# A change to a kernel

A Trainium2 kernel in raw Bass. Each change is traced through the code before it is run; then its result is given, and at the end why.

## The inputs

From the reference program:

~~~python
D_MODEL = 2048
BATCH = 1
SEQ = 256
DEPTH = 1
GLA_W = 3 * D_MODEL // 8
MLSTM_W = 3 * D_MODEL // 8
SGU_W = D_MODEL - GLA_W - MLSTM_W
GLA_HEADS = 4
GLA_DV = GLA_W // GLA_HEADS
GLA_DK = GLA_DV // 2
GLA_GATE_RANK = 16
GLA_GATE_TAU = 16.0
MLSTM_HEADS = 4
MLSTM_DV = MLSTM_W // MLSTM_HEADS
MLSTM_DK = MLSTM_DV // 2
CONV_WIDTH = 4
SGU_GROUPS = 4
SGU_CH = SGU_W // SGU_GROUPS
SGU_BLOCK = 128
REC_CHUNK = 64
D_FF = -(-8 * D_MODEL // 768) * 256
EPS = 1e-6
kernel_name = "hymba_style_gla_mlstm_gmlp_hybrid"
_drawn_inputs = setup_inputs
def setup_inputs(seed: int = 0) -> dict:
    key = jax.random.key(seed)
    ks = jax.random.split(key, 20)
    L, D = DEPTH, D_MODEL
    nrm = lambda k, shape, scale: jax.random.normal(k, shape, jnp.float32) * scale
    p = sum(_proj_sizes())
    gk = GLA_HEADS * GLA_DK
    mk = MLSTM_HEADS * MLSTM_DK
    return {
        "x": nrm(ks[0], (BATCH, SEQ, D), 1.0),
        "norm_mix": 1.0 + nrm(ks[1], (L, D), 0.1),
        "w_in": nrm(ks[2], (L, D, p), D ** -0.5),
        "gla_a2": nrm(ks[3], (L, GLA_GATE_RANK, gk), GLA_GATE_RANK ** -0.5),
        "gla_ab": nrm(ks[4], (L, gk), 0.1),
        "gla_norm": 1.0 + nrm(ks[5], (L, GLA_W), 0.1),
        "ml_conv": nrm(ks[6], (L, CONV_WIDTH, 2 * mk), CONV_WIDTH ** -0.5),
        "ml_ib": nrm(ks[7], (L, MLSTM_HEADS), 0.1),
        "ml_fb": 3.0 + 3.0 * jax.random.uniform(ks[8], (L, MLSTM_HEADS), jnp.float32),
        "ml_norm": 1.0 + nrm(ks[9], (L, MLSTM_W), 0.1),
        "sgu_ln_g": 1.0 + nrm(ks[10], (L, SGU_W), 0.1),
        "sgu_ln_b": nrm(ks[11], (L, SGU_W), 0.1),
        "sgu_w": nrm(ks[12], (L, SGU_GROUPS, SGU_BLOCK, SGU_BLOCK), SGU_BLOCK ** -0.5),
        "sgu_b": 1.0 + nrm(ks[13], (L, SGU_GROUPS, SGU_BLOCK), 0.1),
        "w_out": nrm(ks[14], (L, D, D), D ** -0.5),
        "norm_ffn": 1.0 + nrm(ks[15], (L, D), 0.1),
        "w_gu": nrm(ks[16], (L, D, 2 * D_FF), D ** -0.5),
        "w_down": nrm(ks[17], (L, D_FF, D), D_FF ** -0.5),
        "norm_final": 1.0 + nrm(ks[18], (D,), 0.1),
    }
def setup_inputs(seed=0):
    import zlib
    import numpy as np
    out = dict(_drawn_inputs(seed))
    spreads = {}
    factors = {'gla_ab': 3.929, 'ml_ib': 64.0, 'sgu_ln_b': 2.737}
    for name, (base, spread) in spreads.items():
        noise = np.random.default_rng([zlib.crc32(name.encode()), seed]).standard_normal(out[name].shape)
        drawn = base * np.exp(spread * noise) if base else spread * noise
        out[name] = __import__('jax').numpy.asarray(drawn.astype(out[name].dtype))
    for name, factor in factors.items():
        out[name] = (out[name] * factor).astype(out[name].dtype)
    return out
~~~

## The kernel

This version passes the check below. Parts that the changes do not touch are left out, as marked.

~~~python
from contextlib import ExitStack
import concourse.bass as bass
from concourse import mybir
F32 = mybir.dt.float32
F32R = mybir.dt.float32r
I8 = mybir.dt.int8
ALU = mybir.AluOpType
ACT = mybir.ActivationFunctionType
AX_X = mybir.AxisListType.X
P = 128
D = 2048
T = 256
NB = T // P
H = 4
DV = 192
DK = 96
AW = H * DV
CW = D - 2 * AW
RANK = 16
TAU = 16.0
FF = 5632
EPS = 1e-6
KC = D // P
FC = FF // P
GW = 512
# ... lines 26 to 30 left out
MQ, MK, MV, MO, MI, MF = 2320, 2704, 3088, 3856, 4624, 4628
SU, SV = 4632, 5144
IN_GROUPS = [(GQ, GW, 0), (GW, GW, GW), (2048, 272, 2048), (1024, GW, 1024), (1536, GW, 1536),
             (MQ, GW, MQ), (MQ + GW, GW, MQ + GW), (MO + GW, 264, MO + GW),
             (SV, GW, 0), (SU, GW, MQ), (MQ + 1024, GW, MQ + 1024), (MO, GW, MO)]
TOKW = 4632
UPG = KC // UC
UPD = FC // UC
NG_IN, NG_OUT, NG_FF, NG_DN = len(IN_GROUPS), D // GW, FF // GW, D // GW
# ... lines 40 to 47 left out
V_DN = FF_BASE + FF_SLOTS * NG_FF
MIX_A, MIX_C, MIX_B = [0, 1, 2], [6, 7], [3, 4, 5]
LEVEL_AT, AT_O_A, AT_OT_A = 38, 70, 82
AT_IF, AT_RAW, AT_AM, AT_MB = 66, 74, 78, 87
CONV_AT = [79, 84, 88, 93]
AT_V, AT_U, AT_LN, AT_MIXED, AT_OT_C = 76, 87, (83, 85), 88, 93
AT_TANH, AT_SC, AT_O_B, AT_OT_B, AT_MO = 95, 96, 99, 103, 100
MIXED_A, MIXED_C, MIXED_B = 6, 10, 16
WARM, WARM_X, WARM_W = 8, 4, 5
X_AHEAD = {0: (0,), 2: (1,), 4: (2, 3)}
LAST = 3
OUT_ORDER = [(n, k) for n in (0, 1) for k in MIX_A + MIX_C] + [(n, k) for n in (0, 1) for k in MIX_B] \
    + [(n, k) for n in (2, 3) for k in range(UPG)]
OUT_DONE = [U_OUT + max(i for i, (m, _k) in enumerate(OUT_ORDER) if m == n) + 1 for n in range(NG_OUT)]
SUMMED = 9
def down_order():
    out, q, v = [], U_DN, V_DN
    odd = [1, 3, 5, 7, 9, 11, 13, 15, 17, 19]
    for half in range(2):
        lead = odd[:2] if half == 0 else []
        between = odd[len(lead):len(lead) + SUMMED - 1]
        rest = sorted(set(range(UPD)) - set(range(0, 2 * SUMMED, 2)) - set(lead) - set(between))
        groups = [("pair", k) for k in lead]
        for i in range(SUMMED):
            groups.append(("seven", 2 * i))
            if i < SUMMED - 1:
                groups.append(("pair", between[i]))
        alone = (2, LAST)[half]
        groups += [("pair", k) for k in rest[:-alone]]
        groups += [("left", k) for k in rest[-alone:]] + [("right", k) for k in rest[-alone:]]
        for kind, k in groups:
            out.append((kind, half, k, q, v))
            q += 2 if kind in ("pair", "seven") else 1
            v += {"pair": 2, "seven": 4}.get(kind, 1)
    return out, v
DOWN, V_END = down_order()
SLOT_OF = {}
for _kind, _half, _k, _q, _v in DOWN:
    SLOT_OF[_q] = _v
    if _kind in ("pair", "seven"):
        SLOT_OF[_q + 1] = _v + 1
LAST_SEVEN = [max(i for i, d in enumerate(DOWN) if d[0] == "seven" and d[1] == h) for h in range(2)]
FIRST_RIGHT = [i for i, d in enumerate(DOWN) if d[1] == 1][0]
SPLIT = [(0, 5), (5, 7), (7, SUMMED)]
SPLIT_AT = [1, 5, 9]
OUT_AT = [112, 116, 123]
OUT_T_AT = [111, 115, 122]
def hybrid_layer(nc, x, norm_mix, w_in, gla_a2, gla_ab, gla_norm, ml_conv, ml_ib, ml_fb, ml_norm,
                 sgu_ln_g, sgu_ln_b, sgu_w, sgu_b, w_out, norm_ffn, w_gu, w_down, norm_final, out):
    ctx = ExitStack()
    with ctx:
        def sb(name, shape, dt=F32, where=None, align=32):
            return (where or ctx).enter_context(nc.sbuf_tensor(name, shape, dt, align_bytes=align))
        sems = {}
        def sem(name):
# ... lines 103 to 108 stand in the diff
        ss_x, ms_x, rs_x = stat[:, 0:2], stat[:, 2:4], stat[:, 4:6]
        ss_h, ms_h, rs_h = stat[:, 6:14], stat[:, 14:16], stat[:, 16:18]
        half_rs_h, half_rs2_h = stat[:, 18:20], stat[:, 20:22]
        ss_f, ms_f, rs_f = stat[:, 22:30], stat[:, 30:32], stat[:, 32:34]
        ss_a, ms_a, rs_a = stat[:, 34:42], stat[:, 42:50], stat[:, 50:58]
        minus_half = stat[:, 58:66]
        bn_c = stat[:, 66:78]
        mv_c = stat[:, 78:82]
        rs_c = stat[:, 82:84]
        tot_h, tot_f = stat[:, 84:86], stat[:, 86:88]
        stat_b = sb("stat_b", [P, 80])
        aT = stat_b[:, 0:8]
        mT = stat_b[:, 8:16]
        maxT = stat_b[:, 16:24]
        em = stat_b[:, 24:32]
        den = stat_b[:, 32:40]
        rden = stat_b[:, 40:48]
        ss_b, ms_b, rs_b, fac_b = stat_b[:, 48:56], stat_b[:, 56:64], stat_b[:, 64:72], stat_b[:, 72:80]
        raw = sb("raw", [P, R, UC * GW], align=1024)
        w_hi = sb("w_hi", [P, R, UC * GW], F32R)
        w_lo = sb("w_lo", [P, R, UC * GW], F32R)
        wide = ExitStack()
        hT_hi = sb("hT_hi", [P, KC, T], F32R, wide)
        hT_lo = sb("hT_lo", [P, KC, T], F32R, wide)
        wide.close()
# ... lines 134 to 139 stand in the diff
        ff_sum = sb("ff_sum", [P, 2, UC, GW])
# ... lines 141 to 146 stand in the diff
        tok = sb("tok", [P, NB, TOKW], where=early)
        qT = sb("qT", [DK, H, T], where=early)
        kT = sb("kT", [DK, H, T], where=early)
        cum = sb("cum", [DK, H, T], where=early)
        gwork = sb("gwork", [DK, 2080 + H * T], where=early)
        scA = sb("scA", [P, H, T], where=early)
        scB = sb("scB", [P, H, P], where=early)
        levels = sb("levels", [P, 8, P], I8, early)
        gates = sb("gates", [H, 6, T], where=early)
        cols96 = sb("cols96", [DK, 36], where=early)
        ib_fb = sb("ib_fb", [H, 2], where=early)
        a2 = sb("a2", [RANK, H * DK], where=early)
        ga1T = sb("ga1T", [RANK, T], where=early)
        ones = sb("ones", [P, T], where=early)
        mixT_rows = scA[:, 0, :]
        early.close()
        late = ExitStack()
        actT_hi = sb("actT_hi", [P, FC, T], F32R, late, align=1024)
        actT_lo = sb("actT_lo", [P, FC, T], F32R, late, align=1024)
        gate_s = sb("gate_s", [P, NB, GW], where=late)
        act_tok = sb("act_tok", [P, NB, GW], where=late)
        s_lo = sb("s_lo", [P, SUMMED, 2, P], F32R, late, align=512)
        up_s = sb("up_s", [P, NB, GW], where=late)
        late.close()
# ... lines 171 to 180 stand in the diff
        rowsB = mixT_rows[0:H + 32, P:P + DK]
        x1f = x1[:, :, :].rearrange("p b n -> p (b n)")
        gn_row, mn_row = x1f[:, 0:AW], x1f[:, AW:2 * AW]
        lng_row, lnb_row = x1f[:, 1536:2048], x1f[:, 2048:2560]
        sguw = x1f[:, 2560:3072].rearrange("p (g s) -> p g s", g=H)
        sguT = x1f[:, 3072:3584].rearrange("p (g s) -> p g s", g=H)
        g_dif = gwork[:, 0:H * T]
        g_q = gwork[:, H * T:H * T + H * T // 2]
        g_tmp = gwork[:, H * T:2 * H * T]
        g_k = gwork[:, 2080:2080 + H * T]
        PAD = T + 4
        def a21(t, g0, g1):
            return t[:, 0:4 * SUMMED, :].rearrange("p (g c) t -> p g c t", c=4)[:, g0:g1, 0, P:2 * P]
        def summands(g0, g1):
            return ((s_hi[:, g0:g1, 0:2, :], s_lo[:, g0:g1, :, :], s_32[:, g0:g1, :, :]),
                    (s_hi[:, g0:g1, 2, :], a21(actT_hi, g0, g1), a21(actT_hi32, g0, g1)),
                    (s_hi[:, g0:g1, 3, :], a21(actT_lo, g0, g1), a21(actT_lo32, g0, g1)))
        def gl_u(b):
            return tok[:, b, GG:GG + GW]
        def gl_v(b):
            return tok[:, b, GV:GV + GW]
# ... lines 202 to 206 left out
        mx = ctx.enter_context(nc.psum_tensor("mx", [P, 4, GW], F32))
        loaded = [sem(f"w_loaded{s}") for s in range(R)]
        hi_ready, lo_ready, unit_used = sem("w_hi_ready"), sem("w_lo_ready"), sem("unit_used")
        def weights(w, row0, c0, width):
            return w[row0:row0 + UC * P, bass.ds(c0, width)].rearrange("(k p) n -> p k n", p=P)
        block = ctx.enter_context(nc.Block())
        @block.sync
        def _(sp):
            def load(w, u, slot, row0, c0, width, first=False):
                if not first:
                    sp.wait_ge(lo_ready, u - R + 1)
                sp.dma_start(raw[:, slot, 0:UC * width].rearrange("p (k n) -> p k n", k=UC),
                             weights(w, row0, c0, width)).then_inc(loaded[slot], 16)
            sp.dma_start(rowsN[:, :], norm_mix.rearrange("(c p) -> c p", p=P)).then_inc(sem("norm_loaded"), 16)
            for u in range(U_OUT):
                for q in X_AHEAD.get(u, ()):
                    for b in range(NB):
                        sp.dma_start(xin[:, b, q * GW:(q + 1) * GW],
                                     x[b * P:(b + 1) * P, q * GW:(q + 1) * GW]).then_inc(sem(f"x_loaded{b}{q}"), 16)
                c0, width, _at = IN_GROUPS[u // UPG]
                load(w_in, u, u % R, (u % UPG) * UC * P, c0, width, first=u < R)
# ... lines 228 to 248 left out
            for kind, half, k, q, _v in DOWN:
                if kind in ("pair", "seven"):
# ... lines 251 to 254 left out
            for b in range(NB):
                for q in range(4):
                    sp.wait_ge(sem(f"y{b}_ready"), q + 1)
                    sp.dma_start(out[b * P:(b + 1) * P, q * GW:(q + 1) * GW],
                                 x1[:, b, q * GW:(q + 1) * GW]).then_inc(sem("y_stored"), 16)
            sp.wait_ge(sem("y_stored"), 16 * 4 * NB)
        @block.gpsimd
        def _(pool):
# ... lines 263 to 267 left out
            def rsqrt_mean(dst, tmp, total, n, eps, done):
                link(pool.tensor_scalar(tmp, total, 1.0 / n, eps, ALU.mult, ALU.add))
                pool.tensor_tensor(dst, tmp, minus_half[:, 0:dst.shape[1]], ALU.pow).then_inc(done, 1)
            link(pool.memset(ident[:, :], 0.0))
            pool.affine_select(out=ident[:, :], in_=ident[:, :], compare_op=ALU.not_equal, fill=1.0, base=0,
# ... lines 273 to 275 left out
            for dst, src in ((rowsA[0:KC, :], norm_ffn.rearrange("(c p) -> c p", p=P)), (rowsA[KC:KC + H, :], sgu_b),
                             (rowsB[0:H, :], gla_ab.rearrange("(h d) -> h d", d=DK)),
                             (rowsB[H:H + 32, :], ml_conv.rearrange("j (g d) -> (j g) d", d=DK))):
                pool.dma_start(dst, src).then_inc(sem("rows_loaded"), 16)
            pool.dma_start(sguw, sgu_w.rearrange("g t s -> t g s")).then_inc(sem("sguw_loaded"), 16)
            for dst, src in ((a2[:, :], gla_a2), (ib_fb[:, 0:1], ml_ib.rearrange("(h a) -> h a", a=1)),
# ... lines 282 to 284 left out
                pool.dma_start(dst, src).then_inc(sem("small_loaded"), 16)
            pool.memset(ones[:, :], 1.0).then_inc(sem("consts"), 1)
            pool.wait_ge(sem("x_squared"), NB)
            rsqrt_mean(rs_x, ms_x, ss_x, D, EPS, sem("rs_x_ready"))
# ... lines 289 to 321 left out
            for b in range(NB):
                pool.dma_start(x1[:, b, :], x[b * P:(b + 1) * P, :]).then_inc(sem("x_again"), 16)
            pool.wait_ge(sem("tot_h_ready"), 1)
            rsqrt_mean(rs_h, ms_h, tot_h, D, EPS, sem("rs_h_ready"))
            pool.wait_ge(sem("residual_added"), 2 * NG_OUT)
            for b in range(NB):
                pool.dma_start(x1_kept[b * P:(b + 1) * P, :], x1[:, b, :]).then_inc(sem("x1_stored"), 16)
# ... lines 329 to 331 left out
            for b in range(NB):
                pool.dma_start(x1[:, b, :], x1_kept[b * P:(b + 1) * P, :]).then_inc(sem("x1_back"), 16)
            pool.dma_start(nf_row[:, :], norm_final.partition_broadcast(P)).then_inc(sem("nf_loaded"), 16)
            for b in range(NB):
                pool.wait_ge(sem("tot_f_ready"), b + 1)
                rsqrt_mean(rs_f[:, b:b + 1], ms_f[:, b:b + 1], tot_f[:, b:b + 1], D, EPS, sem("rs_f_ready"))
        @block.scalar
        def _(act):
            act.wait_ge(sem("ident_ready"), 1)
            act.activation(stat[:, 88:89], ident[:, 0:1], ACT.Copy).then_inc(sem("table_warm"), 1)
# ... lines 342 to 347 left out
            def transposed_high(bank, c, dst, scale, done):
                for i in range(2):
                    act.activation(dst[:, c + i, :], mx[:, bank, i * T:(i + 1) * T], ACT.Copy, scale=scale(c + i))\
                       .then_inc(done, 1)
            def mix_high(batch, bank, c):
                act.wait_ge(sem("mixT_psum"), batch + 1)
                transposed_high(bank, c, mixT_hi, lambda _c: 0.5, sem("mix_hi"))
            def evacuate(g):
                _c0, width, at = IN_GROUPS[g]
                act.wait_ge(unit_used, (g + 1) * UPG)
                if g == 0:
                    act.wait_ge(sem("rs_x_ready"), 1)
                    act.wait_ge(sem("hT_lo_ready"), KC)
# ... lines 361 to 364 left out
                for b in range(NB):
                    act.activation(tok[:, b, at:at + width], acc[:, (g % 2) * 2 + b, 0:width], ACT.Copy,
# ... lines 367 to 371 left out
            def squares(start, v0, ss, done):
                act.wait_ge(start, 1)
                for b in range(NB):
                    for h in range(H):
                        act.activation(tok[:, b, v0 + h * DV:v0 + (h + 1) * DV],
                                       mx[:, 2 * b + h // 2, (h % 2) * DV:(h % 2 + 1) * DV], ACT.Square,
                                       accum_out=ss[:, b * H + h:b * H + h + 1]).then_inc(done, 1)
            def out_squares(n):
                for b in range(NB):
                    act.wait_ge(sem("residual_added"), 2 * n + b + 1)
                    act.activation(scA[:, 0:2, :].rearrange("p h t -> p (h t)"), x1[:, b, n * GW:(n + 1) * GW],
# ... lines 383 to 385 left out
            def out_high(n):
                act.wait_ge(sem("x1T_psum"), n + 1)
                for i in range(2):
                    transposed_high((n % 2) * 2 + i, 4 * n + 2 * i, hT_hi, lambda c: cols[:, KC + c:KC + c + 1],
                                    sem("h2T_hi_ready"))
            act.wait_ge(sem("cols_ready"), 1)
            for b in range(KC // 2):
# ... lines 393 to 395 left out
            for u in range(UPG, U_FF):
# ... lines 397 to 400 left out
                if u in (8, 9):
                    b = u - 8
                    act.activation(junk, xin[:, b, :], ACT.Square, accum_out=ss_x[:, b:b + 1])\
# ... lines 404 to 420 left out
                if u == 45:
                    act.wait_ge(sem("in_out"), 2 * 5)
                    act.wait_ge(sem("gla_qk_psum"), 1)
                    for b in range(NB):
                        act.activation(tok[:, b, 0:AW], tok[:, b, GG:GG + AW], ACT.Tanh, scale=0.5)\
# ... lines 426 to 449 left out
                for at, n_in, buf, col, name in ((AT_V, 18, gl_v, 0, "v"), (AT_U, 20, gl_u, MQ, "u")):
                    if u == at:
# ... lines 452 to 455 left out
                        for b in range(NB):
                            act.activation(buf(b), tok[:, b, col:col + GW], ACT.Square)\
# ... lines 458 to 465 left out
                if u == AT_MO:
                    act.wait_ge(sem("in_out"), 2 * NG_IN)
                    act.wait_ge(sem("mixT_psum"), 5)
                    for b in range(NB):
                        act.activation(tok[:, b, MQ:MQ + AW], tok[:, b, MO:MO + AW], ACT.Tanh, scale=0.5)\
# ... lines 471 to 484 left out
            def gate_tanh(used, gates_read=None):
# ... lines 486 to 488 left out
                for b in range(NB):
                    act.activation(gate_s[:, b, :], acc[:, b, :], ACT.Tanh, scale=half_rs_h[:, b:b + 1])\
                       .then_inc(sem("gate_tanh"), 1)
            def act_high(groups, c):
                act.wait_ge(sem("actT_psum"), groups)
                act.activation(actT_hi[:, bass.ds(c, 4), :].rearrange("p c t -> p (c t)"),
# ... lines 495 to 508 left out
            def ff_high(j, i, v, c0=0):
                act.wait_ge(loaded[i % R], j * (16 * 2 * UPG // R) + 16 * ((U_FF + i) // R + 1))
                act.wait_ge(unit_used, j * FF_SLOTS + (FF_BASE + v - R + 1))
                act.activation(w_hi[:, v % R, c0:UC * GW], raw[:, i % R, c0:UC * GW], ACT.Copy).then_inc(hi_ready, 1)
# ... lines 513 to 517 left out
            def gate_up(j):
                for kind, k, i, v in FF_ORDER:
                    if kind == "up" and k == 4:
                        act.wait_ge(unit_used, j * FF_SLOTS + (FF_BASE + 12))
                        act.wait_ge(lo_ready, j * FF_SLOTS + (FF_BASE + 13))
                        act.activation(ff_sum[:, 0, 0, :], mx[:, 2, :], ACT.Copy).then_inc(sem("p1_kept"), 1)
                    ff_high(j, i, v)
                    if kind == "seven":
                        ff_high(j, i + 1, v + 1, GW)
                        ff_sum_high(j, 0, v + 2, 2 * k + 1)
                        ff_sum_high(j, 1, v + 3, 2 * k + 2)
                    if kind == "gate" and k == 5:
                        act_high(j, j * 4 - 4)
                    if kind == "up" and k == 6:
                        act.wait_ge(sem("gate_folded"), j * 2)
                        gate_tanh(j * FF_SLOTS + (FF_BASE + 14), j * 2)
            first_gate_up()
            with act.Fori(1, NG_FF) as j:
                gate_up(j)
            def down_squares(n):
                for b in range(NB):
                    act.wait_ge(sem("residual_added"), 2 * NG_OUT + 2 * n + b + 1)
                    act.activation(junk_f[:, 0:GW], x1[:, b, n * GW:(n + 1) * GW], ACT.Square,
                                   accum_out=ss_f[:, b * NG_DN + n:b * NG_DN + n + 1]).then_inc(sem("f_squared"), 1)
                    act.wait_ge(sem("f_squared"), 2 * n + b + 1)
            def down_high(v, q, c0=0):
                act.wait_ge(loaded[q % R], 16 * (q // R + 1))
                act.wait_ge(unit_used, v - R + 1)
                act.activation(w_hi[:, v % R, c0:UC * GW], raw[:, q % R, c0:UC * GW], ACT.Copy).then_inc(hi_ready, 1)
            def sum_high(v, src, made):
                act.wait_ge(sem("w_sums"), made)
                act.wait_ge(unit_used, v - R + 1)
                act.activation(w_hi[:, v % R, :], src[:, :, :].rearrange("p k n -> p (k n)"), ACT.Copy).then_inc(hi_ready, 1)
# ... lines 551 to 556 left out
            for i, (kind, half, k, q, v) in enumerate(DOWN):
                down_high(v, q)
                if kind == "pair":
                    down_high(v + 1, q + 1)
                if kind == "seven":
                    sevens += 1
                    down_high(v + 1, q + 1, GW)
                    sum_high(v + 2, gate_s, 2 * sevens - 1)
                    sum_high(v + 3, act_tok, 2 * sevens)
# ... lines 566 to 574 left out
            for q in range(4):
                y = x1[:, 1, q * GW:(q + 1) * GW]
# ... lines 577 to 580 left out
        def _(dve):
# ... lines 582 to 591 left out
            def transposed_low(bank, c, hi, lo, scale, done):
                for i in range(2):
                    dve.scalar_tensor_tensor(out=lo[:, c + i, :], in0=mx[:, bank, i * T:(i + 1) * T], scalar=scale(c + i),
                                             in1=hi[:, c + i, :].bitcast(F32), op0=ALU.mult, op1=ALU.subtract)\
                       .then_inc(done, 1)
            def mix_low(batch, bank, c):
                dve.wait_ge(sem("mix_hi"), 2 * (batch + 1))
                transposed_low(bank, c, mixT_hi, mixT_lo, lambda _c: 0.5, sem("mix_lo"))
            dve.wait_ge(sem("colsT_psum"), 1)
            dve.tensor_copy(cols[:, 0:KC], acc[:, 2, 0:KC]).then_inc(sem("cols_ready"), 1)
            for b in range(KC // 2):
# ... lines 603 to 647 left out
            def gla_pick(i):
                half = P >> i
                for b, dst in enumerate((scA[:, :, 0:P], scB[:, :, :])):
                    upper = dst.rearrange("p h (n a r) -> p h n a r", a=2, r=half)[:, :, :, 1, :]
# ... lines 652 to 660 left out
            def out_add(n):
                dve.wait_ge(unit_used, OUT_DONE[n])
                dve.wait_ge(sem("x_again"), 16 * NB)
                for b in range(NB):
                    dst = x1[:, b, n * GW:(n + 1) * GW]
                    dve.tensor_tensor(dst, acc[:, 2 * (n % 2) + b, :], dst, ALU.add).then_inc(sem("residual_added"), 1)
            def out_low(n):
                for i in range(2):
                    dve.wait_ge(sem("h2T_hi_ready"), 4 * n + 2 * i + 2)
                    transposed_low((n % 2) * 2 + i, 4 * n + 2 * i, hT_hi, hT_lo, lambda c: cols[:, KC + c:KC + c + 1],
                                   sem("h2T_lo_ready"))
            for u in range(UPG, U_FF):
                g = u // UPG
                low(u, u % R, IN_GROUPS[g][1] if g < NG_IN else GW)
                if u == 13:
                    dve.wait_ge(sem("rowsT_psum"), 1)
                    dve.tensor_copy(cols[:, KC:2 * KC + H], mx[:, 0, 0:KC + H]).then_inc(sem("rowsT_read"), 1)
# ... lines 678 to 681 left out
                if u == 28:
                    dve.wait_ge(sem("gla_lev_psum"), 1)
                    dve.wait_ge(sem("consts"), 5)
                    for b, dst in enumerate((scA[:, :, 0:P], scB[:, :, :])):
                        dve.copy_predicated(dst, levels[:, 7, :].unsqueeze(1).to_broadcast([P, H, P]),
# ... lines 687 to 707 left out
                if u in (46, 50):
# ... lines 709 to 711 left out
                    step(dve.scalar_tensor_tensor(out=tok[:, b, GG:GG + AW], in0=tok[:, b, 0:AW], scalar=1.0,
                                                  in1=tok[:, b, GG:GG + AW], op0=ALU.add, op1=ALU.mult))
                    settle()
                    dve.tensor_tensor(tok[:, b, GG:GG + AW], tok[:, b, GG:GG + AW], gn_row, ALU.mult)\
                       .then_inc(sem("gla_gate"), 1)
                if u == AT_O_A + 5:
                    dve.wait_ge(sem("rs_a_ready"), 1)
                    dve.wait_ge(sem("gla_gate"), NB)
                    for b in range(NB):
                        for h in range(H):
                            dst = tok[:, b, GG + h * DV:GG + (h + 1) * DV]
                            dve.scalar_tensor_tensor(out=dst, in0=mx[:, 2 * b + h // 2, (h % 2) * DV:(h % 2 + 1) * DV],
                                                     scalar=rs_a[:, b * H + h:b * H + h + 1], in1=dst,
# ... lines 725 to 755 left out
                if u in CONV_AT:
                    dve.wait_ge(sem("ml_q_raw"), 1)
                    dve.wait_ge(sem("ml_k_raw"), 1)
                    pair = [(c, (qT if c < H else kT)[:, c % H, :]) for c in (2 * CONV_AT.index(u), 2 * CONV_AT.index(u) + 1)]
                    for c, dst in pair:
                        step(dve.tensor_scalar(dst, mraw[:, c, 0:T], cols96[:, H + c:H + c + 1], None, ALU.mult))
                    for tap in range(1, 4):
                        for c, dst in pair:
                            dve.wait_ge(sem("dve_chain"), chain[0] - 1 if tap < 3 or c % 2 == 0 else chain[0])
                            w = cols96[:, H + 8 * tap + c:H + 8 * tap + c + 1]
                            ins = dve.scalar_tensor_tensor(out=dst, in0=mraw[:, c, tap:tap + T], scalar=w, in1=dst,
# ... lines 767 to 788 left out
                for at, buf, col, name in ((AT_V, gl_v, 0, "v"), (AT_U, gl_u, MQ, "u")):
                    for b in range(NB):
                        src = tok[:, b, col:col + GW]
                        if u == at + 1 + b:
# ... lines 793 to 795 left out
                            dve.tensor_tensor(buf(b), buf(b), src, ALU.mult).then_inc(sem(f"gelu_arg_{name}"), 1)
                        if u == at + 4 + b:
                            dve.wait_ge(sem(f"gelu_tanh_{name}"), b + 1)
                            ins = dve.scalar_tensor_tensor(out=src, in0=buf(b), scalar=1.0, in1=src,
# ... lines 800 to 802 left out
                            else:
                                step(ins)
                                settle()
                                step(dve.bn_stats(out=bn_c[:, 6 * b:6 * b + 6], in_=src))
# ... lines 807 to 809 left out
                for b in range(NB):
                    if u == AT_LN[b]:
                        dve.wait_ge(sem("rs_c_ready"), 1)
                        v = tok[:, b, 0:GW]
# ... lines 814 to 818 left out
                if u == AT_MIXED + 4:
                    dve.wait_ge(sem("sgu_psum"), 1)
                    dve.wait_ge(sem("sgu_u"), NB)
                    for b in range(NB):
                        for h in range(H):
                            dst = tok[:, b, MQ + h * P:MQ + (h + 1) * P]
                            dve.scalar_tensor_tensor(out=dst, in0=mx[:, b, h * P:(h + 1) * P],
                                                     scalar=cols[:, 2 * KC + h:2 * KC + h + 1], in1=dst,
# ... lines 827 to 830 left out
                if u == AT_SC + 3:
# ... lines 832 to 834 left out
                    for s, src in ((scA[:, :, :], mx[:, 2:4, :].rearrange("p k n -> p (k n)")), (scB[:, :, :], mx[:, 1, :])):
                        s = s.rearrange("p h t -> p (h t)")
                        dve.scalar_tensor_tensor(out=s, in0=src, scalar=scale, in1=s, op0=ALU.mult, op1=ALU.mult)\
                           .then_inc(sem("ml_scored"), 1)
                if u == AT_MO + 2:
                    for b in range(NB):
                        dve.wait_ge(sem("ml_gate_tanh"), b + 1)
                        dve.scalar_tensor_tensor(out=tok[:, b, MO:MO + AW], in0=tok[:, b, MQ:MQ + AW], scalar=1.0,
# ... lines 843 to 858 left out
                if u == AT_O_B + 4:
# ... lines 860 to 863 left out
                    for b in range(NB):
                        for h in range(H):
                            dst = tok[:, b, MO + h * DV:MO + (h + 1) * DV]
                            dve.scalar_tensor_tensor(out=dst, in0=mx[:, 2 * b + h // 2, (h % 2) * DV:(h % 2 + 1) * DV],
                                                     scalar=fac_b[:, b * H + h:b * H + h + 1], in1=dst,
# ... lines 869 to 877 left out
            def gated(tanhs):
                for b in range(NB):
                    dve.wait_ge(sem("gate_tanh"), tanhs + b + 1)
                    dve.scalar_tensor_tensor(out=gate_s[:, b, :], in0=gate_s[:, b, :], scalar=1.0, in1=acc[:, b, :],
                                             op0=ALU.add, op1=ALU.mult).then_inc(sem("gate_used"), 1)
            def up_part(b):
                return up_s[:, b, :]
            def activate_folded(groups, used):
                for b in range(NB):
                    if b == 0:
                        dve.wait_ge(sem("up_block0"), groups)
                        dve.wait_ge(sem("up_folded"), groups * 2)
# ... lines 890 to 892 left out
                    if b == 0:
                        dve.wait_ge(sem("gate_used"), groups * 2 + 2)
                        dve.wait_ge(sem("actT_psum"), groups)
                    dve.wait_ge(sem("up_whole"), groups * 2 + (b - 1))
                    dve.scalar_tensor_tensor(out=act_tok[:, b, :], in0=up_part(b), scalar=half_rs2_h[:, b:b + 1],
                                             in1=gate_s[:, b, :], op0=ALU.mult, op1=ALU.mult)\
                       .then_inc(sem("act_ready"), 1)
            def activate(used, gates_done):
                dve.wait_ge(unit_used, used)
                dve.wait_ge(sem("gate_used"), gates_done)
                for b in range(NB):
                    dve.scalar_tensor_tensor(out=act_tok[:, b, :], in0=acc[:, 2 + b, :], scalar=half_rs2_h[:, b:b + 1],
                                             in1=gate_s[:, b, :], op0=ALU.mult, op1=ALU.mult)\
                       .then_inc(sem("act_ready"), 1)
            def act_low(groups, c, summed=False):
                dve.wait_ge(sem("act_hi"), groups)
                d = bass.ds(c, 4)
                dve.tensor_tensor(actT_lo[:, d, :].rearrange("p c t -> p (c t)"), mx[:, 0:2, :].rearrange("p k n -> p (k n)"),
                                  actT_hi[:, d, :].rearrange("p c t -> p (c t)").bitcast(F32), ALU.subtract)\
                   .then_inc(sem("act_lo_made" if summed else "act_lo"), 1)
# ... lines 913 to 927 left out
            def ff_summands():
                dve.wait_ge(sem("x1_stored"), 16 * NB)
                dve.wait_ge(sem("x1T_psum"), NG_OUT)
                dve.wait_ge(sem("h2T_lo_ready"), KC)
# ... lines 932 to 971 left out
            def ff_low(j, i, v, c0=0):
                dve.wait_ge(hi_ready, j * FF_SLOTS + (FF_BASE + v + 1))
                dve.tensor_tensor(w_lo[:, v % R, c0:UC * GW], raw[:, i % R, c0:UC * GW],
                                  w_hi[:, v % R, c0:UC * GW].bitcast(F32), ALU.subtract).then_inc(lo_ready, 1)
# ... lines 976 to 1012 left out
            def gate_up(j, opening=False, summed=True):
                for kind, k, i, v in FF_ORDER:
                    if kind == "seven":
                        ff_weight_sums(j, i, k, opening)
                    ff_low(j, i, v)
                    if kind == "seven":
                        ff_low(j, i + 1, v + 1, GW)
                        ff_sum_low(j, 0, v + 2)
                        ff_sum_low(j, 1, v + 3)
                    if kind == "gate" and k == 4:
                        if opening:
                            activate(FF_SLOTS + FF_BASE, 2)
                        else:
                            activate_folded(j - 1, j * FF_SLOTS + FF_BASE)
                    if kind == "gate" and k == 5:
                        act_low(j, j * 4 - 4, summed)
                        if summed:
                            act_sums(j, bass.ds(j - 1, 1))
                    if kind == "up":
                        if k == 5:
                            fold_gate(j)
                        if k == 6:
                            fold_up(j)
                        if k == 7:
                            gated(j * 2)
            first_gate_up()
            gate_up(1, True)
            with dve.Fori(2, SUMMED + 1) as j:
                gate_up(j)
            gate_up(SUMMED + 1, summed=False)
            def down_add(n, b, used):
                if n == NG_DN - 1 and b == 0:
                    dve.wait_ge(sem("last_block0"), 1)
                else:
                    dve.wait_ge(unit_used, used)
                dst = x1[:, b, n * GW:(n + 1) * GW]
                dve.tensor_tensor(dst, acc[:, 2 * (n % 2) + b, :], dst, ALU.add).then_inc(sem("residual_added"), 1)
            def norm_row(n, b):
                dve.wait_ge(sem("f_squared"), 2 * n + b + 1)
                dve.wait_ge(sem("nf_loaded"), 16)
                y = x1[:, b, n * GW:(n + 1) * GW]
                dve.tensor_tensor(y, y, nf_row[:, n * GW:(n + 1) * GW], ALU.mult).then_inc(sem("nf_times"), 1)
            def down_low(v, q, c0=0):
                dve.wait_ge(hi_ready, v + 1)
                dve.tensor_tensor(w_lo[:, v % R, c0:UC * GW], raw[:, q % R, c0:UC * GW],
                                  w_hi[:, v % R, c0:UC * GW].bitcast(F32), ALU.subtract).then_inc(lo_ready, 1)
            def sum_low(v, src):
                dve.wait_ge(hi_ready, v + 1)
                dve.tensor_tensor(w_lo[:, v % R, :], src[:, :, :].rearrange("p k n -> p (k n)"),
                                  w_hi[:, v % R, :].bitcast(F32), ALU.subtract).then_inc(lo_ready, 1)
            def weight_sums(q, made, earlier):
# ... lines 1064 to 1070 left out
                dve.tensor_tensor(gate_s[:, :, :], raw[:, a + 1, :].rearrange("p (k n) -> p k n", k=UC),
# ... lines 1072 to 1074 left out
                step(dve.tensor_tensor(act_tok[:, 0, :], raw[:, a + 1, GW:2 * GW], gate_s[:, 0, :], ALU.subtract))
                settle()
                dve.tensor_tensor(act_tok[:, 1, :], raw[:, a, GW:2 * GW], act_tok[:, 0, :], ALU.subtract)\
# ... lines 1078 to 1082 left out
            def folded_parts(half):
                x = [[x1[:, b, (2 * half + i) * GW:(2 * half + i + 1) * GW] for i in range(2)] for b in range(NB)]
                return x, gate_s[:, 0, :], gate_s[:, 1, :]
# ... lines 1086 to 1106 left out
            for i, (kind, half, k, q, v) in enumerate(DOWN):
# ... lines 1108 to 1113 left out
                if kind == "pair":
# ... lines 1115 to 1117 left out
                if kind == "seven":
# ... lines 1119 to 1122 left out
                    sum_low(v + 2, gate_s)
# ... lines 1124 to 1126 left out
                    sum_low(v + 3, act_tok)
# ... lines 1128 to 1143 left out
            for b in range(NB):
                down_add(NG_DN - 1, b, V_END)
                dve.wait_ge(sem("f_squared"), 2 * (NG_DN - 1) + b + 1)
                dve.tensor_reduce(out=tot_f[:, b:b + 1], in_=ss_f[:, b * NG_DN:(b + 1) * NG_DN], axis=AX_X, op=ALU.add)\
                   .then_inc(sem("tot_f_ready"), 1)
                norm_row(NG_DN - 1, b)
                if b == 0:
                    dve.wait_ge(sem("nf_times"), 2 * NG_DN - 1)
                    dve.wait_ge(sem("rs_f_ready"), 1)
                    for q in range(4):
                        y = x1[:, 0, q * GW:(q + 1) * GW]
                        dve.tensor_scalar(y, y, rs_f[:, 0:1], None, ALU.mult).then_inc(sem("y0_ready"), 1)
        @block.tensor
# ... lines 1157 to 1162 stand in the diff
                    tb = slice(b * P, (b + 1) * P)
                    wh, wl = (w[:, slot, i * width:(i + 1) * width] for w in (w_hi, w_lo))
                    pe.matmul(o, hi[:, c + i, tb], wh, start=first and i == 0, stop=False)
                    pe.matmul(o, hi[:, c + i, tb], wl, start=False, stop=False)
                    ins = pe.matmul(o, lo[:, c + i, tb], wh, start=False, stop=last and i == UC - 1)
                return ins
            def unit(u, slot, *rest):
                pe.wait_ge(lo_ready, u + 1)
                for b in range(NB):
                    ins = unit_block(b, slot, *rest)
# ... lines 1173 to 1180 left out
                pe.wait_ge(lo_ready, 1)
                for o, i, tb in chunks:
                    ins = pe.matmul(o, hT_hi[:, i, tb], w_lo[:, 0, i * GW:(i + 1) * GW], start=False, stop=False)
                ins.then_inc(unit_used, 1)
            pe.wait_ge(sem("ident_ready"), 1)
            def x_transposed(b):
                if b >= 4:
                    pe.wait_ge(sem("hT_lo_ready"), 2 * (b - 3))
                for t in range(NB):
                    if b % 2 == 0:
# ... lines 1191 to 1197 stand in the diff
                    pe.matmul(acc[:, 3, 0:P], ident[:, :], ident[:, :], start=True, stop=True)
            keep_warm(WARM)
            pe.wait_ge(sem("norm_loaded"), 16)
            transpose(acc[:, 2, 0:KC], rowsN, KC).then_inc(sem("colsT_psum"), 1)
            keep_warm(WARM_X)
            x_transposed(0)
            x_transposed(1)
            keep_warm(WARM_W)
            def heads_transposed(q0, k0, done):
                for s, c0 in enumerate((q0, k0)):
                    for h in range(H):
                        for b in range(NB):
                            ins = transpose(mx[0:DK, 2 * s + h // 2, (h % 2) * T + b * P:(h % 2) * T + (b + 1) * P],
                                            tok[:, b, c0 + h * DK:c0 + (h + 1) * DK], P)
                ins.then_inc(done, 1)
            def scores(q, k, bank):
                for b in range(NB):
                    for h in range(H):
                        at = slice(h * T + b * P, h * T + (b + 1) * P)
                        ins = pe.matmul(mx[:, bank + b, h * P:(h + 1) * P], k[:, at], q[:, at], start=True, stop=True)
                return ins
            def attend(v0, with_den):
                for b in range(NB):
                    for h in range(H):
                        bank = 2 * b + h // 2
                        for lo, width, is_den in (((h % 2) * DV, DV, False), (2 * DV + h % 2, 1, True)):
                            if is_den and not with_den:
                                continue
                            o = mx[:, bank, lo:lo + width]
                            terms = [(scA[:, h, b * P:(b + 1) * P], 0)] + ([(scB[:, h, :], 1)] if b else [])
                            for n, (s, kb) in enumerate(terms):
                                v = ones[:, 0:1] if is_den else tok[:, kb, v0 + h * DV:v0 + (h + 1) * DV]
                                ins = pe.matmul(o, s, v, start=n == 0, stop=n == len(terms) - 1)
                return ins
            def mixed_transposed(banks, columns):
# ... lines 1233 to 1240 stand in the diff
                if n < 2:
                    pe.wait_ge(sem("mix_lo"), MIXED_B)
                else:
                    pe.wait_ge(sem("h2T_lo_ready"), 4 * (n - 1))
# ... lines 1245 to 1252 stand in the diff
                if g < NG_IN:
                    if g == 0:
                        pe.wait_ge(sem("hT_lo_ready"), UC * (k + 1))
                    if g >= 2 and k == 0:
                        pe.wait_ge(sem("in_out"), 2 * (g - 1))
                    if u == 0:
                        first_unit()
                    else:
                        unit(u, u % R, IN_GROUPS[g][1], hT_hi, hT_lo, UC * k, 2 * (g % 2), k == 0, k == UPG - 1)
                else:
# ... lines 1263 to 1274 left out
                if u == 9:
                    pe.wait_ge(sem("rows_loaded"), 16 * 4)
                    pe.wait_ge(sem("hT_lo_ready"), KC)
                    transpose(mx[:, 0, 0:KC + H], rowsA, KC + H)
# ... lines 1279 to 1293 left out
                if u == 27:
                    pe.wait_ge(sem("in_out"), 6)
                    for b in range(NB):
                        ins = transpose(mx[0:RANK, 2, b * P:(b + 1) * P], tok[:, b, GA1:GA1 + RANK], P)
# ... lines 1298 to 1331 left out
                if u == AT_IF:
                    pe.wait_ge(sem("in_out"), 16)
                    for s, c0 in enumerate((MI, MF)):
                        for b in range(NB):
                            ins = transpose(mx[0:H, 3, s * T + b * P:s * T + (b + 1) * P], tok[:, b, c0:c0 + H], P)
# ... lines 1337 to 1341 left out
                if u == AT_MIXED:
                    pe.wait_ge(sem("sgu_v"), NB)
                    pe.wait_ge(sem("mix_lo"), MIXED_A)
                    for b in range(NB):
                        for h in range(H):
                            ins = pe.matmul(mx[:, b, h * P:(h + 1) * P], sguT[:, h, :], tok[:, b, h * P:(h + 1) * P],
# ... lines 1348 to 1381 left out
                    pe.wait_ge(sem("in_out"), 22)
                    attend(MV, True).then_inc(sem("ml_o"), 1)
                if u == AT_OT_B:
                    pe.wait_ge(sem("ml_out"), NB * H)
                    mixed_transposed((0, 1, 2), (MO, MO + T, MO + 2 * T))
                for n in range(NG_OUT - 1):
                    if u == OUT_T_AT[n]:
                        x1_transposed(n)
            def act_transposed(ready, banks_read=None):
                pe.wait_ge(sem("act_ready"), ready)
                if banks_read is not None:
# ... lines 1393 to 1400 stand in the diff
                    if k == 0:
                        pe.wait_ge(sem("residual_added"), 2 * (NG_OUT - 1))
                    if k == UPG:
                        pe.wait_ge(sem("residual_added"), 2 * NG_OUT)
                    if k < UPG:
                        pe.wait_ge(sem("h2T_lo_ready"), UC * (k + 1))
                    unit(U_FF + k, k % R, GW, hT_hi, hT_lo, UC * (k % UPG), 2 * (k // UPG), k % UPG == 0, k % UPG == UPG - 1)
                    if k == 2:
                        x1_transposed(NG_OUT - 1)
            def ff_product(o, a, w, first, last):
                pe.matmul(o, a[0], w[0], start=first, stop=False)
# ... lines 1412 to 1444 left out
            def gate_up(j, opening=False):
                for kind, k, _i, v in FF_ORDER:
                    if v == 0:
                        pe.wait_ge(sem("gate_used"), j * 2)
                    if kind == "seven":
                        if opening and k == 0:
                            pe.wait_ge(sem("ff_lo_ready"), 1)
                        ff_seven(j, k, v)
                    else:
                        ff_unit(j, k, v, kind == "up")
                    if v == 0:
                        act_transposed(j * 2, None if opening else j - 1)
            first_gate_up()
            gate_up(1, True)
            with pe.Fori(2, NG_FF) as j:
                gate_up(j)
            opened = set()
            def product(bank, a, w, half, last):
                first = (half, bank) not in opened
                opened.add((half, bank))
                o = (acc if bank < 4 else mx)[:, bank % 4, :]
# ... lines 1466 to 1468 left out
            def down_unit(v, k, half, right, last):
                pe.wait_ge(lo_ready, v + 1)
                for b in range(NB):
                    for i in range(UC):
                        a = [t[:, UC * k + i, b * P:(b + 1) * P] for t in (actT_hi, actT_lo)]
# ... lines 1474 to 1476 left out
            def down_seven(v, k, half, last, first):
                g = k // 2
                s1, s3 = ((s_hi[:, g, i, :], s_lo[:, g, i, :]) for i in range(2))
                s2, s4 = ((s_hi[:, g, 2 + i, :], t[:, 4 * g, P:2 * P]) for i, t in enumerate((actT_hi, actT_lo)))
                a11, a12_, a22_ = ((actT_hi[:, c, tb], actT_lo[:, c, tb])
# ... lines 1482 to 1506 left out
            for i, (kind, half, k, q, v) in enumerate(DOWN):
# ... lines 1508 to 1510 left out
                if kind in ("pair", "left"):
# ... lines 1512 to 1514 left out
                if kind == "pair":
# ... lines 1516 to 1524 left out
            for b in range(NB):
                for k in range(UPD - LAST, UPD):
# ... lines 1527 to 1529 left out
                    ins = unit_block(b, v % R, GW, actT_hi, actT_lo, UC * k, 2, False, k == UPD - 1)
# ... lines 1531 to 1536 left out
def kernel(**inputs):
# ... lines 1538 to 1542 left out
    for name in _INS:
# ... lines 1544 to 1547 left out
        args.append(nc.dram_tensor(f"in_{name}", a.shape, mybir.dt.from_np(a.dtype), kind="ExternalInput").ap())
    out = nc.dram_tensor("y", (T, D), F32, kind="ExternalOutput").ap()
    hybrid_layer(nc, *args, out)
    result = run_bass_kernel_spmd(nc, [arrays], core_ids=[0])
    return result.results[0]["y"].reshape(1, T, D)
~~~

## The check

Each version is built for the chip and then run in the instruction-level simulator with its race detector on. The run must end, and the outputs must be finite and agree with the reference within bounds. A version can fail by a data race, a semaphore race, a deadlock, NaN or inf, wrong values, a read of memory that it has not written, or a refusal by the build. The simulator fills memory that was never written with NaN and refuses most reads of bytes that still belong to an earlier tile.

## Change 1, to the kernel above

~~~diff
--- before.py
+++ after.py
@@ -103,6 +103,9 @@
             if name not in sems:
                 sems[name] = ctx.enter_context(nc.semaphore(name))
             return sems[name]
+        bits = ExitStack()
+        ident_bits = sb("ident_bits", [P, P], F32R, bits)
+        bits.close()
         ident = sb("ident", [P, P])
         cols = sb("cols", [P, 36])
         stat = sb("stat", [P, 96])
@@ -134,6 +137,9 @@
         s_hi = sb("s_hi", [P, 10, 4, P], F32R)
         nf_row = sb("nf_row", [P, D])
         junk_f = sb("junk_f", [P, 2 * GW])
+        bits = ExitStack()
+        x1_bits = sb("x1_bits", [P, NB, D], F32R, bits)
+        bits.close()
         resid = ExitStack()
         x1 = sb("x1", [P, NB, D], where=resid)
         resid.close()
@@ -141,6 +147,10 @@
         ff_hi = sb("ff_hi", [P, UC, 4, P], F32R)
         ff_lo = sb("ff_lo", [P, UC, 4, P], F32R)
         x1_kept = nc.dram_tensor("x1_kept", (T, D), F32, kind="Internal").ap()
+        bits = ExitStack()
+        sb("mixT_gap", [P, 2 * KC, T], F32, bits, align=1024)
+        tok_bits = sb("tok_bits", [P, NB, TOKW], F32R, bits)
+        bits.close()
         early = ExitStack()
         mixT_hi = sb("mixT_hi", [P, KC, T], F32R, early, align=1024)
         mixT_lo = sb("mixT_lo", [P, KC, T], F32R, early, align=1024)
@@ -171,10 +181,12 @@
         plain = ExitStack()
         actT_hi32 = sb("actT_hi32", [P, FC, T], F32, plain, align=1024)
         actT_lo32 = sb("actT_lo32", [P, FC, T], F32, plain, align=1024)
-        sb("plain_gap", [P, 2 * NB, GW], F32, plain)
+        sb("gate_gap", [P, NB, GW], F32, plain)
+        act_tok_bits = sb("act_tok_bits", [P, NB, GW], F32R, plain)
         s_32 = sb("s_32", [P, SUMMED, 2, P], F32, plain, align=512)
         plain.close()
         xin = tok[:, :, :].rearrange("p b n -> p (b n)")[:, 0:NB * D].rearrange("p (b n) -> p b n", b=NB)
+        xin_bits = tok_bits[:, :, :].rearrange("p b n -> p (b n)")[:, 0:NB * D].rearrange("p (b n) -> p b n", b=NB)
         junk = tok[:, :, :].rearrange("p b n -> p (b n)")[:, NB * D:NB * D + D]
         rowsN = tok[:, :, :].rearrange("p b n -> p (b n)")[0:KC, 6200:6328]
         rowsA = mixT_rows[0:KC + H, 0:P]
@@ -1157,6 +1169,8 @@
         def _(pe):
             def transpose(dst, src, n):
                 return pe.transpose(dst, src, ident[0:n, 0:n])
+            def transpose_bits(dst, src):
+                return pe.transpose(dst.bitcast(F32R), src, ident_bits[:, :])
             def unit_block(b, slot, width, hi, lo, c, bank, first, last):
                 for i in range(UC):
                     o = acc[:, bank + b, 0:width]
@@ -1191,7 +1205,8 @@
                         pe.wait_ge(sem(f"x_loaded{t}{b // 2}"), 16)
                     for i in range(2):
                         c = 2 * b + i
-                        ins = transpose(mx[:, b % 4, i * T + t * P:i * T + (t + 1) * P], xin[:, t, c * P:(c + 1) * P], P)
+                        ins = transpose_bits(mx[:, b % 4, i * T + t * P:i * T + (t + 1) * P],
+                                             xin_bits[:, t, c * P:(c + 1) * P])
                 ins.then_inc(sem("xT_psum"), 1)
             def keep_warm(n):
                 for _ in range(n):
@@ -1233,8 +1248,8 @@
                 for bank, c0 in zip(banks, columns):
                     for i in range(2):
                         for b in range(NB):
-                            ins = transpose(mx[:, bank, i * T + b * P:i * T + (b + 1) * P],
-                                            tok[:, b, c0 + i * P:c0 + (i + 1) * P], P)
+                            ins = transpose_bits(mx[:, bank, i * T + b * P:i * T + (b + 1) * P],
+                                                 tok_bits[:, b, c0 + i * P:c0 + (i + 1) * P])
                     ins.then_inc(sem("mixT_psum"), 1)
             def x1_transposed(n):
                 pe.wait_ge(sem("residual_added"), 2 * (n + 1))
@@ -1245,8 +1260,8 @@
                 for i in range(4):
                     for b in range(NB):
                         c = 4 * n + i
-                        ins = transpose(mx[:, (n % 2) * 2 + i // 2, (i % 2) * T + b * P:(i % 2) * T + (b + 1) * P],
-                                        x1[:, b, c * P:(c + 1) * P], P)
+                        ins = transpose_bits(mx[:, (n % 2) * 2 + i // 2, (i % 2) * T + b * P:(i % 2) * T + (b + 1) * P],
+                                             x1_bits[:, b, c * P:(c + 1) * P])
                 ins.then_inc(sem("x1T_psum"), 1)
             for u in range(U_FF):
                 g, k = divmod(u, UPG)
@@ -1393,8 +1408,8 @@
                     pe.wait_ge(sem("act_lo"), banks_read)
                 for i in range(4):
                     for b in range(NB):
-                        ins = transpose(mx[:, i // 2, (i % 2) * T + b * P:(i % 2) * T + (b + 1) * P],
-                                        act_tok[:, b, i * P:(i + 1) * P], P)
+                        ins = transpose_bits(mx[:, i // 2, (i % 2) * T + b * P:(i % 2) * T + (b + 1) * P],
+                                             act_tok_bits[:, b, i * P:(i + 1) * P])
                 ins.then_inc(sem("actT_psum"), 1)
             def first_gate_up():
                 for k in range(2 * UPG):
~~~

### Trace

1. The hunks in order.
- H1: adds `ident_bits` [128,128] F32R, closed, directly ahead of `ident`.
- H2: adds `x1_bits` [128,2,2048] F32R, closed, ahead of `x1`.
- H3: adds `mixT_gap` [128,32,256] F32 (align 1024) and `tok_bits` [128,2,4632] F32R, closed, ahead of `early`.
- H4: splits `plain_gap` [P, 4, 512] into `gate_gap` [P,2,512] and `act_tok_bits` [P,2,512] F32R, and adds the view `xin_bits`.
- H5: adds `transpose_bits`, with `dst.bitcast(F32R)` and the full `ident_bits`.
- H6: `x_transposed` reads `xin_bits` into `mx` banks `b % 4`.
- H7: `mixed_transposed` reads `tok_bits`.
- H8: `x1_transposed` reads `x1_bits`.
- H9: `act_transposed` reads `act_tok_bits`, writing `mx` banks 0 and 1.
No wait or increment changes.

2. H1: does `ident_bits` name the bytes of `ident`? Both are 128*4 = 512 B per partition with align 32. `bits.close()` runs before `ident = sb("ident", [P, P])`, and no allocation sits between them. The allocator must give back the top for this to hold. The existing pairs depend on that: `early.close()` then `late`, and `late.close()` then `plain`. With the same top and the same alignment, the start is the same. The writer is Pool (`memset(ident)`, then `affine_select`), and PE executes `pe.wait_ge(sem("ident_ready"), 1)` before any transpose. The line carrying the increment is left out, but `keep_warm` reads the same bytes behind the same wait. The values 0.0 and 1.0 have the same bits in both dtypes.

3. H2: `x1_bits` is 2*2048*4 = 16384 B at the top after `junk_f`, and `x1` is the same size, opened right after the close. Later, `ff_sum`, `ff_hi` and `ff_lo` take that top again. `OUT_ORDER` runs k over 0..7, so UPG = 8 and UC = 2. Their sizes are 2*2*512*4 = 8192, 2*4*128*4 = 4096 and 4096, which is 16384 in all. This overlay was present before, and the new name moves nothing after it.

4. H3: are `tok_bits` and `tok` at the same offset? The gap is 2*16*256*4 = 32768 B from a 1024-aligned start. In `early`, `mixT_hi` is 16*256*4 = 16384 B at that 1024-aligned start, and `mixT_lo` takes the next 16384 B, which is already a multiple of 1024. Both end at start + 32768. `tok_bits` and `tok` follow at align 32, each 2*4632*4 = 37056 B. `x1_kept` ahead of the stacks is DRAM. The temporary stack is 69824 B, less than `early`, which holds the same amount and more, so the peak does not rise.

5. H4: `actT_hi32` and `actT_lo32` mirror `actT_hi` and `actT_lo`, 44*256*4 = 45056 B each, which is 44*1024. Then `gate_gap` is 2*512*4 = 4096 B, matching `gate_s`, and `act_tok_bits` is 4096 B, matching `act_tok`. The old gap was 4*512*4 = 8192 B and the new pair totals 8192 B, so `s_32` stays at the address of `s_lo`. `xin_bits` takes the first 4096 elements of the 9264-element flat row, as `xin` does.

6. Operand rules for H5. Source and identity are both F32R, so the two PE inputs agree. The output is `dst.bitcast(F32R)` in PSUM. The Trainium skill's PSUM page says TensorE writes fp32 there except for transposes, which write the input dtype uncast. An F32R input therefore needs an F32R output, and the bitcast supplies it. The element is 4 bytes, so the pairing of 1- and 2-byte transposes does not arise. Each output is 128 columns, 512 B. The largest offset is T + P = 384, and 384 + 128 = 512 columns, inside one bank.

7. Does every converted site use n = 128? `transpose_bits` has no n. `x_transposed` passed P and reads c*P:(c+1)*P with c up to 15, ending at 2048. `mixed_transposed`, `x1_transposed` and `act_transposed` all passed P. Narrow ones stay F32, such as `rowsN` with KC = 16, `rowsA` with KC + H = 20, and the RANK and MI/MF columns. `heads_transposed` has 96-wide sources and also stays F32.

8. Does F32R lose mantissa bits? Writing to an F32R tensor such as `w_hi` must lose some, since `w_lo = raw - w_hi` is taken as the remainder. The sources here are written as F32: `xin` by DMA, `tok` and `x1` by DVE, `act_tok` by DVE. If the transpose rounded like a product, `mx` would hold only high parts, costing accuracy. The same page's "write the input dtype uncast" describes a transpose as moving elements without conversion, and nothing printed shows rounding on a read. This stays a residual risk, since the skill does not say how F32R source bits are carried.

9. Does a builder check object to F32R operands produced by F32 writers? The operands are separately declared F32R tensors, not bitcasts of F32 SBUF tensors. The kernel already writes some bytes under two dtypes: `summands` lists `s_lo` beside `s_32` over the same bytes, and `down_seven` feeds `s_lo` to PE. The deciding builder rule is not visible, but that arrangement already builds.

10. Writers before reads, `x_transposed`: b = 0 waits `x_loaded00` and `x_loaded10` at 16. These cover q = 0, columns 0..511, and c = 0..3 for b = 0 and 1 stays inside. b = 2 waits q = 1 for c = 4..7, and b = 7 reads c = 14, 15, covered by the q = 3 wait made at b = 6. Bank reuse at b = 4 waits `hT_lo_ready` 2, the two reads of bank 0; b = 7 waits 8. A DMA's full 16 means its data landed.

11. `x1_transposed`: n = 0 waits `residual_added` 2, both DVE adds to columns 0..511. Banks 0 and 1 are freed by `mix_lo` MIXED_B. n = 2 waits 6 and `h2T_lo_ready` 4, the reads of n = 0; n = 3 waits 8 and 8. The source is then stored by Pool, a read beside a read. `ff_summands` waits `x1T_psum` at NG_OUT = 4 before the overlay is written, and that increment sits on the last transpose of each call.

12. `mixed_transposed`: at `AT_OT_B`, `ml_out` NB*H = 8 covers the eight products into MO..MO+768. Columns MO + 2T + 256 = MO + 768 stay in bounds. The wait for the SGU call falls in left-out lines, but the diff does not touch it.

13. `act_transposed`: j = 1 waits `act_ready` 2, both blocks. j = 2 waits 4 and `act_lo` 1, and j = 10 waits 20 and 9. DVE rewrites `act_tok` only after `wait_ge(sem("actT_psum"), groups)`. The views have fixed addresses, so `Fori` adds no new register offset. A faster PE still meets the same waits, and MATMULs complete in program order, so one increment on the last transpose covers its call.

14. Do mixed dtypes in `mx` mislead later readers? ACT and DVE read `mx` as F32, the same 4-byte words at the same addresses. F32 product groups into these banks begin with `start=True`, and transposes accumulate nothing.

15. Weighing. The four alias offsets agree byte for byte, every wait is kept, and shapes and dtypes match per instruction. The riskiest new access is `transpose_bits` on unrounded F32 data such as `x1_bits`. It rests on transposes writing their input uncast, with `return pe.transpose(dst.bitcast(F32R), src, ident_bits[:, :])` keeping all three dtypes equal. A builder objection or a silent rounding are the remaining ways to fail. The forecast is a pass.

Verdict before the run: it passes the check (chance of passing: 80 in 100).

### Result

The version read memory that it had not written, or went out of bounds.

~~~text
RuntimeError: Attempt to read data for sbuf tensor ident_bits (id: 6) accessed memory that's potentially conflicting with
  - ident (line 100, 
~~~

## Why change 1 failed

Another version passed the same check. Against the failing version (the hunks that bear on the fault; 2 others are left out):

~~~diff
--- before.py
+++ after.py
@@ -103,10 +104,6 @@
             if name not in sems:
                 sems[name] = ctx.enter_context(nc.semaphore(name))
             return sems[name]
-        bits = ExitStack()
-        ident_bits = sb("ident_bits", [P, P], F32R, bits)
-        bits.close()
-        ident = sb("ident", [P, P])
         cols = sb("cols", [P, 36])
         stat = sb("stat", [P, 96])
         ss_x, ms_x, rs_x = stat[:, 0:2], stat[:, 2:4], stat[:, 4:6]
@@ -137,9 +134,6 @@
         s_hi = sb("s_hi", [P, 10, 4, P], F32R)
         nf_row = sb("nf_row", [P, D])
         junk_f = sb("junk_f", [P, 2 * GW])
-        bits = ExitStack()
-        x1_bits = sb("x1_bits", [P, NB, D], F32R, bits)
-        bits.close()
         resid = ExitStack()
         x1 = sb("x1", [P, NB, D], where=resid)
         resid.close()
@@ -147,10 +141,6 @@
         ff_hi = sb("ff_hi", [P, UC, 4, P], F32R)
         ff_lo = sb("ff_lo", [P, UC, 4, P], F32R)
         x1_kept = nc.dram_tensor("x1_kept", (T, D), F32, kind="Internal").ap()
-        bits = ExitStack()
-        sb("mixT_gap", [P, 2 * KC, T], F32, bits, align=1024)
-        tok_bits = sb("tok_bits", [P, NB, TOKW], F32R, bits)
-        bits.close()
         early = ExitStack()
         mixT_hi = sb("mixT_hi", [P, KC, T], F32R, early, align=1024)
         mixT_lo = sb("mixT_lo", [P, KC, T], F32R, early, align=1024)
@@ -170,23 +160,20 @@
         ones = sb("ones", [P, T], where=early)
         mixT_rows = scA[:, 0, :]
         early.close()
-        late = ExitStack()
-        actT_hi = sb("actT_hi", [P, FC, T], F32R, late, align=1024)
-        actT_lo = sb("actT_lo", [P, FC, T], F32R, late, align=1024)
-        gate_s = sb("gate_s", [P, NB, GW], where=late)
-        act_tok = sb("act_tok", [P, NB, GW], where=late)
-        s_lo = sb("s_lo", [P, SUMMED, 2, P], F32R, late, align=512)
-        up_s = sb("up_s", [P, NB, GW], where=late)
-        late.close()
         plain = ExitStack()
         actT_hi32 = sb("actT_hi32", [P, FC, T], F32, plain, align=1024)
         actT_lo32 = sb("actT_lo32", [P, FC, T], F32, plain, align=1024)
-        sb("gate_gap", [P, NB, GW], F32, plain)
-        act_tok_bits = sb("act_tok_bits", [P, NB, GW], F32R, plain)
+        sb("plain_gap", [P, 2 * NB, GW], F32, plain)
         s_32 = sb("s_32", [P, SUMMED, 2, P], F32, plain, align=512)
         plain.close()
+        actT_hi = sb("actT_hi", [P, FC, T], F32R, align=1024)
+        actT_lo = sb("actT_lo", [P, FC, T], F32R, align=1024)
+        gate_s = sb("gate_s", [P, NB, GW])
+        act_tok = sb("act_tok", [P, NB, GW])
+        s_lo = sb("s_lo", [P, SUMMED, 2, P], F32R, align=512)
+        up_s = sb("up_s", [P, NB, GW])
+        ident = sb("ident", [P, P])
         xin = tok[:, :, :].rearrange("p b n -> p (b n)")[:, 0:NB * D].rearrange("p (b n) -> p b n", b=NB)
-        xin_bits = tok_bits[:, :, :].rearrange("p b n -> p (b n)")[:, 0:NB * D].rearrange("p (b n) -> p b n", b=NB)
         junk = tok[:, :, :].rearrange("p b n -> p (b n)")[:, NB * D:NB * D + D]
         rowsN = tok[:, :, :].rearrange("p b n -> p (b n)")[0:KC, 6200:6328]
         rowsA = mixT_rows[0:KC + H, 0:P]
@@ -1169,8 +1155,6 @@
         def _(pe):
             def transpose(dst, src, n):
                 return pe.transpose(dst, src, ident[0:n, 0:n])
-            def transpose_bits(dst, src):
-                return pe.transpose(dst.bitcast(F32R), src, ident_bits[:, :])
             def unit_block(b, slot, width, hi, lo, c, bank, first, last):
                 for i in range(UC):
                     o = acc[:, bank + b, 0:width]
@@ -1205,8 +1189,7 @@
                         pe.wait_ge(sem(f"x_loaded{t}{b // 2}"), 16)
                     for i in range(2):
                         c = 2 * b + i
-                        ins = transpose_bits(mx[:, b % 4, i * T + t * P:i * T + (t + 1) * P],
-                                             xin_bits[:, t, c * P:(c + 1) * P])
+                        ins = transpose(mx[:, b % 4, i * T + t * P:i * T + (t + 1) * P], xin[:, t, c * P:(c + 1) * P], P)
                 ins.then_inc(sem("xT_psum"), 1)
             def keep_warm(n):
                 for _ in range(n):
@@ -1248,8 +1231,8 @@
                 for bank, c0 in zip(banks, columns):
                     for i in range(2):
                         for b in range(NB):
-                            ins = transpose_bits(mx[:, bank, i * T + b * P:i * T + (b + 1) * P],
-                                                 tok_bits[:, b, c0 + i * P:c0 + (i + 1) * P])
+                            ins = transpose(mx[:, bank, i * T + b * P:i * T + (b + 1) * P],
+                                            tok[:, b, c0 + i * P:c0 + (i + 1) * P], P)
                     ins.then_inc(sem("mixT_psum"), 1)
             def x1_transposed(n):
                 pe.wait_ge(sem("residual_added"), 2 * (n + 1))
@@ -1260,8 +1243,8 @@
                 for i in range(4):
                     for b in range(NB):
                         c = 4 * n + i
-                        ins = transpose_bits(mx[:, (n % 2) * 2 + i // 2, (i % 2) * T + b * P:(i % 2) * T + (b + 1) * P],
-                                             x1_bits[:, b, c * P:(c + 1) * P])
+                        ins = transpose(mx[:, (n % 2) * 2 + i // 2, (i % 2) * T + b * P:(i % 2) * T + (b + 1) * P],
+                                        x1[:, b, c * P:(c + 1) * P], P)
                 ins.then_inc(sem("x1T_psum"), 1)
             for u in range(U_FF):
                 g, k = divmod(u, UPG)
@@ -1408,8 +1391,8 @@
                     pe.wait_ge(sem("act_lo"), banks_read)
                 for i in range(4):
                     for b in range(NB):
-                        ins = transpose_bits(mx[:, i // 2, (i % 2) * T + b * P:(i % 2) * T + (b + 1) * P],
-                                             act_tok_bits[:, b, i * P:(i + 1) * P])
+                        ins = transpose(mx[:, i // 2, (i % 2) * T + b * P:(i % 2) * T + (b + 1) * P],
+                                        act_tok[:, b, i * P:(i + 1) * P], P)
                 ins.then_inc(sem("actT_psum"), 1)
             def first_gate_up():
                 for k in range(2 * UPG):
~~~

The rule comes from the message: most reads are refused when the bytes under their name belong to another tensor. The check's text agrees, since it "refuses most reads of bytes that still belong to an earlier tile".

`ident_bits` is allocated and closed, and `ident` then takes the same 512 bytes per partition. Pool writes them only as `ident` (`pool.memset(ident[:, :], 0.0)`, then `affine_select`). No printed line writes `ident_bits`. PE reads it in `transpose_bits`; in the printed PE code the first call is in `x_transposed(0)`, though the part of the message shown names no instruction.

Allocation order alone is not the test. In the passing kernel, `tok` and `mixT_hi` are read although `late` and `plain` reserve their bytes afterwards. The difference that the printed lines show is that those reads go through the name that wrote the bytes.

`xin_bits`, `tok_bits`, `x1_bits` and `act_tok_bits` are also names that their printed writers do not use: those use `xin`, `tok`, `x1` and `act_tok`. Whether their reads would be refused too was not run.

The repair deletes every `_bits` name and returns the calls to `transpose(...)`. That withdraws the alias rather than working around it. The same diff also moves `ident` and the tensors of `late` behind `plain` and leaves them open, but the reported read of `ident_bits` is gone because the name is gone.

A chip has no tensor names. The address is shared, and `ident_ready` orders the writes before the reads, so on this fault only the checker objects. Whether an F32R transpose keeps every bit was not run.

The trace in hindsight. Step 2 went wrong. It asked "does `ident_bits` name the bytes of `ident`?" and treated equal addresses plus the `ident_ready` wait as enough, noting that Pool writes `ident`. It assumed that the checker follows addresses only. The printed `pool.memset(ident[:, :], 0.0)` beside `ident_bits[:, :]` in `transpose_bits` shows a read under a name that nothing writes, and the check states that ownership matters.

Step 10, headed "Writers before reads", examined only timing and not the name written. Steps 11 to 13 repeat that omission for the other aliases.

Step 9 came closest but asked only about a builder rule. It leaned on `s_lo` beside `s_32`, claiming that "the kernel already writes some bytes under two dtypes". The printed `summands` only groups views; the lines that write through them are left out, so it is no precedent for reading under a name that was never written.

Step 15 left the simulator's ownership check off its list of remaining ways to fail. The offset arithmetic in steps 2 to 5 holds.

To carry over. When a change reads existing SBUF bytes through a second, overlapping tensor of another dtype, check that some instruction wrote those bytes under the name being read; for most reads, matching addresses and a semaphore wait do not satisfy this simulator.
